# A change to a kernel

A Trainium2 kernel in raw Bass. Each change is traced through the code before it is run; then its result is given, and at the end why.

## The inputs

From the reference program:

~~~python
D_MODEL = 1024
BATCH = 1
SEQ = 512
DEPTH = 2
MIX_WIDTH = 2 * D_MODEL
RET_WIDTH = MIX_WIDTH // 4
SSD_WIDTH = MIX_WIDTH // 2
FOX_WIDTH = MIX_WIDTH // 4
RET_HEAD_DIM = 128
RET_HEADS = RET_WIDTH // RET_HEAD_DIM
SSD_HEAD_DIM = 64
SSD_HEADS = SSD_WIDTH // SSD_HEAD_DIM
SSD_GROUPS = 2
SSD_STATE = 128
CONV_K = 4
CONV_DIM = SSD_WIDTH + 2 * SSD_GROUPS * SSD_STATE
FOX_HEAD_DIM = 64
FOX_HEADS = FOX_WIDTH // FOX_HEAD_DIM
CHUNK = 128
Q_BLOCK = 128
ROPE_BASE = 10000.0
EPS = 1e-6
IN_SIZES = (RET_WIDTH, RET_WIDTH, RET_WIDTH, RET_WIDTH,
            CONV_DIM, SSD_HEADS, SSD_WIDTH,
            FOX_WIDTH, FOX_WIDTH, FOX_WIDTH, FOX_WIDTH,
            FOX_HEADS)
N_IN = sum(IN_SIZES)
IN_OFFSETS = tuple(int(v) for v in np.cumsum(IN_SIZES)[:-1])
D_MIX = D_MODEL
D_FF = 2816
NSA_HEADS = 8
NSA_KV_GROUPS = 2
NSA_HEAD_DIM = 64
NSA_GROUP_SIZE = NSA_HEADS // NSA_KV_GROUPS
NSA_OUT = NSA_HEADS * NSA_HEAD_DIM
NSA_KV_DIM = NSA_KV_GROUPS * NSA_HEAD_DIM
def setup_inputs(seed=0):
    out = dict(first_inputs(seed))
    for name, value in second_inputs(seed + 1).items():
        if name != "x":
            out[name + "_2"] = value
    return out
def setup_inputs(seed=0):
    import zlib
    import numpy as np
    out = dict(_drawn_inputs(seed))
    spreads = {}
    factors = {'norm_g': 5.457,
     'conv_b': 6.82,
     'd_skip': 114.6,
     'ssd_norm_g': 8.0,
     'b_forget': 3.563,
     'final_g': 2.686,
     'cmp_pe_2': 5.096,
     'gla_wa2_2': 3.189,
     'gla_ba_2': 8.0,
     'gla_norm_g_2': 7.535}
    for name, (base, spread) in spreads.items():
        noise = np.random.default_rng([zlib.crc32(name.encode()), seed]).standard_normal(out[name].shape)
        drawn = base * np.exp(spread * noise) if base else spread * noise
        out[name] = __import__('jax').numpy.asarray(drawn.astype(out[name].dtype))
    for name, factor in factors.items():
        out[name] = (out[name] * factor).astype(out[name].dtype)
    return out
~~~

## The kernel

This version passes the check below. Parts that the changes do not touch are left out, as marked.

~~~python
from collections import Counter
from contextlib import ExitStack
import numpy as np
import concourse.bass as bass
from concourse import mybir
from concourse.alu_op_type import AluOpType as ALU
F32 = mybir.dt.float32
F32R = mybir.dt.float32r
I32 = mybir.dt.int32
ACT = mybir.ActivationFunctionType
AX = mybir.AxisListType
P = 128
T = 512
NT = T // P
D = 1024
KD = D // P
DEPTH = 2
UC = 256
UNIT = KD * UC
SLOTS = 2
# ... lines 21 to 30 left out
FF = 2816
KF = FF // P
# ... lines 33 to 37 left out
ALPHA = (2.0 * DEPTH) ** 0.25
# ... lines 39 to 42 left out
P2N = 53
# ... lines 44 to 52 left out
def split3(ap, a):
    return ap.rearrange("p (a b) -> p a b", a=a)
def spread(ap, n):
    return ap.unsqueeze(2).broadcast_to([ap.shape[0], ap.shape[1], n])
def repeat(ap, n):
    return ap.unsqueeze(1).broadcast_to([ap.shape[0], n, ap.shape[1]])
class Stream:
    def __init__(self, loaded, high, low, offset=0):
        self.loaded, self.high, self.low, self.offset = loaded, high, low, offset
        self.units, self.freed = [], []
# ... lines 63 to 67 left out
    def slot(self, u):
        return (u + self.offset) % SLOTS
# ... lines 70 to 97 left out
def build(nc, dr, out):
    ctx = ExitStack()
    with ctx:
# ... lines 101 to 132 left out
        PS = ctx.enter_context(nc.psum_tensor("PS", [P, 8, 512], F32))
# ... lines 134 to 139 left out
        par = sb("par", P1N)
        X = split3(x_all[:, :], KD)
        XS = xs_all[:, :].rearrange("p (a k t) -> p a k t", a=2, k=KD)
        RAW = split3(w_raw[:, :], SLOTS)
        WP = w_parts[:, :].rearrange("p (s a n) -> p s a n", s=SLOTS, a=2)
# ... lines 145 to 156 left out
        class Arena:
            def __init__(self, name, n):
                phase[0].close()
                phase[0] = ExitStack()
                self.n, self.at = n, 0
                self.t = sb(f"{name}_buffers", n, stack=phase[0])
            def take(self, n):
                assert self.at + n <= self.n, self.at + n
                self.at += n
                return self.t[:, self.at - n:self.at]
            def parts(self, name, n):
                return sb(name, n, F32R, stack=phase[0])
# ... lines 169 to 348 left out
                def copy(s):
                    n = self.width(s)
                    dve.wait_ge(self.turned, s + 1)
                    if s >= 2:
                        dve.wait_ge(self.weighted, s - 1)
                    dve.tensor_copy(self.pt[:, s % 2, 0:n], PS[:, 6 + s % 2, 0:n]).then_inc(self.copied, 1)
# ... lines 355 to 442 left out
                def copy(s):
                    n = self.blocks(s) * P
                    act.wait_ge(self.turned, 2 * s + 2)
                    if s >= 2:
                        act.wait_ge(self.weighted, s - 1)
                    act.copy(self.pt[:, s % 2, 1, 0:n], PS[:, 5, 0:n]).then_inc(self.copied[1], 1)
# ... lines 449 to 467 left out
                def copy(s):
                    n = self.blocks(s) * P
                    dve.wait_ge(self.turned, 2 * s + 1)
                    if s >= 2:
                        dve.wait_ge(self.weighted, s - 1)
                    dve.tensor_copy(self.pt[:, s % 2, 0, 0:n], PS[:, 4, 0:n]).then_inc(self.copied[0], 1)
# ... lines 474 to 480 left out
        first = ExitStack()
# ... lines 482 to 484 left out
        M = split3(m_all[:, :], 16)
# ... lines 486 to 624 left out
                stream = Stream([sem(f"weights_loaded_{i}") for i in range(SLOTS)], sem("weights_rounded"),
                                sem("weights_lowered"), offset)
# ... lines 627 to 849 left out
        def scan_and_attend(block, l, streams, norm, after):
# ... lines 851 to 1268 left out
            def _(dve):
# ... lines 1270 to 1385 left out
                tiles = (NT - 1, 0, NT - 2, 1)
# ... lines 1387 to 1440 left out
        class LayerNorm:
# ... lines 1442 to 1582 left out
            def scalar(self, act, split=True):
                for k in range(KD):
# ... lines 1585 to 1588 left out
                    act.activation(X[:, k, :], X[:, k, :], ACT.Identity,
                                   bias=self.bias[:, k:k + 1]).then_inc(self.done, 1)
            def gpsimd(self, pool):
                for k in range(KD):
# ... lines 1593 to 1632 stand in the diff
                return self.product, self.product_count(u, PRODUCTS[FFN_UNITS[u][0]])
            def load_first(self, sp, n):
                sp.dma_start(RAW[:, self.slot(n), :], self.source(n)).then_inc(self.loaded[n], 16)
            def round_first(self, dve, n):
                dve.wait_ge(self.loaded[n], 16)
                dve.tensor_copy(WP[:, self.slot(n), 0, :], RAW[:, self.slot(n), :]).then_inc(self.high, 1)
            def lower_first(self, pool, n):
                self.lower(pool, n)
            def lower(self, pool, u):
                b, n = self.slot(u % 2), self.size(u)
                pool.wait_ge(self.high, self.cast_count(u))
                for at in range(0, n, LOWERED):
                    to = min(n, at + LOWERED)
                    last = pool.tensor_tensor(WP[:, b, 1, at:to], RAW[:, b, at:to], WP[:, b, 0, at:to].bitcast(F32),
                                              ALU.subtract)
                last.then_inc(self.low, 1)
# ... lines 1649 to 1682 stand in the diff
                def is_gate(u):
                    q = quad(u)
# ... lines 1685 to 1713 stand in the diff
                    def hidden_low(n, tile):
# ... lines 1715 to 1749 stand in the diff
                @block.tensor
                def _(pe):
                    def product(b, g, k, w, x, start, stop):
                        c = (g * KD + k) * P
                        return pe.matmul(PS[:, 2 * b + g, :], WP[:, slot(b), w, c:c + P], XS[:, x, k, :],
                                         start=start, stop=stop)
                    def unit(b):
                        for g in range(2):
                            for k in range(KD):
# ... lines 1759 to 1831 stand in the diff
                        if k < KD:
                            pe.wait_ge(before.high, k + 1)
                            for g in range(2):
                                for w in range(2):
                                    product(0, g, k, w, 0, k == 0 and w == 0, False)
                        if k:
                            pe.wait_ge(before.low, k)
                            for g in range(2):
                                last = product(0, g, k - 1, 0, 1, False, k == KD)
                                if k == KD:
                                    last.then_inc(self.product, 1)
                    for u in range(1, CONV):
                        pe.wait_ge(self.low, u + 1)
# ... lines 1845 to 1856 stand in the diff
                    def tile_unit(u):
                        act.wait_ge(*gated(u))
                        if u >= 2:
                            act.wait_ge(self.ready, u - 1)
# ... lines 1861 to 1883 stand in the diff
                            act.wait_ge(self.combined, 5 * (q - 2) + 4)
                        act.copy(firsts[:, q % 2, :], bank(q, 0)).then_inc(self.copied, 1)
                    def gate(at, source, sem_, value):
                        act.wait_ge(sem_, value)
# ... lines 1888 to 1920 stand in the diff
                def _(dve):
                    def cast(u):
                        n, b = self.size(u), slot(u % 2)
                        dve.wait_ge(self.loaded[u % 2], 16 * (u // 2 + 1))
                        dve.wait_ge(*self.finished_with(u - 2))
                        dve.tensor_copy(WP[:, b, 0, 0:n], RAW[:, b, 0:n]).then_inc(self.high, 1)
                    def tile_unit(u):
                        dve.wait_ge(self.activated, u + 1)
                        dve.wait_ge(*multiplied(u))
                        if u >= 2:
                            dve.wait_ge(self.hid_low, u - 1)
                        dve.tensor_tensor(pt[:, u % 2, :], PS[:, 2 * (u % 2) + 1, :], gs[:, u % 2, :],
                                          ALU.mult).then_inc(self.ready, 1)
                    def combine_x():
# ... lines 1935 to 1943 left out
                    def x_low(n):
                        dve.wait_ge(self.wide, n + 1)
                        dve.tensor_tensor(xt[:, 1, n], xc[:, n], xt[:, 0, n].bitcast(F32),
                                          ALU.subtract).then_inc(self.sums, 1)
                    def add_quarters(u, q):
                        b = slot(u % 2)
# ... lines 1950 to 1969 stand in the diff
                        z = q % 2
                        dve.wait_ge(self.copied, q + 1)
                        dve.wait_ge(*quad_product(q, 2))
                        dve.tensor_tensor(withouts[:, z, :], firsts[:, z, :], bank(q, 1), ALU.subtract).then_inc(self.combined, 1)
# ... lines 1974 to 1986 left out
                    def upper_right(q):
                        dve.wait_ge(*quad_product(q, 7))
                        dve.tensor_tensor(result(q)[:, 0, HALF:], withouts[:, q % 2, :], bank(q, 2),
                                          ALU.add).then_inc(self.combined, 1)
                    def by_gate(q, at, up, step, count, value):
# ... lines 1992 to 2067 stand in the diff
        def mixer_streams(l, offset):
            stream = Stream([sem(f"mix_weights_loaded_{i}") for i in range(SLOTS)], sem("mix_weights_rounded"),
                            sem("mix_weights_lowered"), offset)
            projected, evacuated = sem("mix_projected"), sem("mix_evacuated")
# ... lines 2072 to 2097 left out
        def mix_tokens(block, l, streams, before, mixing):
# ... lines 2099 to 2102 left out
            M = split3(mixed[:, :], 8)
# ... lines 2104 to 2106 left out
            def take(n):
                at[0] += n
                return room[:, at[0] - n:at[0]]
# ... lines 2110 to 2118 left out
            nm = take(64)
# ... lines 2120 to 2131 left out
            up = split3(over[:, 4864:5920], 2)
            pa, pb = over[:, 5920:6448], over[:, 6448:6976]
            b, kd, kt, qt = one, mag, lgt, e1
# ... lines 2135 to 2141 left out
            EARLY = dict(compressed=2, logits=3, gates=4, keys=5, values=6, k_turned=7)
# ... lines 2143 to 2167 left out
            parts = MixedParts()
# ... lines 2169 to 2176 left out
            def _(pool):
# ... lines 2178 to 2195 left out
                for t in range(2):
                    pool.wait_ge(evacuated, ju + t + 1)
                    src, w, bufs = up[:, t, :], 1, [pa, pb]
                    for n in range(2 + 2 * t):
# ... lines 2200 to 2202 left out
                        half = {(0, 0): 0, (0, 1): 1, (1, 2): 0, (1, 3): 1}.get((t, n))
# ... lines 2204 to 2675 left out
                    def prepare(m, b):
                        if m == KD - 1:
                            dve.wait_ge(projected, first + 6 + 2 * b)
                            after.round_first(dve, b)
# ... lines 2680 to 2812 left out
        ffn = under(own[4], FeedForward, 0, 0, 0, under(own[4], sem, "parameters2_loaded"))
# ... lines 2814 to 2850 left out
        for l in range(DEPTH):
            held.append(mixer_scope)
            last = l + 1 == DEPTH
            with nc.Block() as block:
                with scope_of_segment():
# ... lines 2856 to 2859 left out
                    ffn = FeedForward(l, 1, 0, None)
                    norm = output(block, ffn)
                if not last:
                    with scope_of_segment():
                        after = FeedForward(l + 1, 0, 0, sem("parameters2_loaded"))
                        norm = ffn.build(block, norm, after)
                        ffn = after
# ... lines 2867 to 2931 left out
    return dict(c0=c0, c1=c1, c2=c2, heads=heads, aug_q=aug_q.reshape(40, -1), aug_k=aug_k.reshape(40, -1))
def layout(a):
    def units(w, cols, n):
        L, K, _ = w.shape
        w = w[:, :, cols].reshape(L, K // P, P, len(cols) // n, n)
        return np.ascontiguousarray(w.transpose(0, 3, 2, 1, 4)).reshape(L, len(cols) // n, P, -1)
# ... lines 2938 to 2973 left out
    d["w_in2"] = units(w, cols, UC)
    d["w_gg"] = padded(np.concatenate([w[:, :, r(ga, 16)], np.zeros((DEPTH, D, 16), np.float32),
                                       w[:, :, r(gl, 24)]], axis=2), r(0, 56))
# ... lines 2977 to 2990 stand in the diff
    s[:, 0:64, 0:128] = a["cmp_w2_2"].transpose(0, 2, 1, 3).reshape(DEPTH, 64, 128)
    s[:, :, 128:160] = (a["cmp_pe_2"].reshape(DEPTH, 2, 2, CS, HD).transpose(0, 2, 4, 1, 3)
                        .reshape(DEPTH, P, 2 * CS))
# ... lines 2994 to 3002 left out
def kernel(**inputs):
# ... lines 3004 to 3008 left out
    dr = {k: nc.dram_tensor(f"in_{k}", v.shape, mybir.dt.from_np(v.dtype), kind="ExternalInput").ap()
# ... lines 3010 to 3015 left out
~~~

## The check

Each version is built for the chip and then run in the instruction-level simulator with its race detector on. The run must end, and the outputs must be finite and agree with the reference within bounds. A version can fail by a data race, a semaphore race, a deadlock, NaN or inf, wrong values, a read of memory that it has not written, or a refusal by the build. The simulator fills memory that was never written with NaN and refuses most reads of bytes that still belong to an earlier tile. The race detector takes semaphore waits and drains, with what follows from them, as order. Queue order serves between TensorE's matmuls and transposes, except in the row-tile case below; on another engine it does not order a compute instruction's write after an earlier compute instruction's read, whatever the distance. It also counts as data races, when nothing orders them, two engines on one PSUM bank and 32-partition quadrant, reads included; two matmuls from different row tiles of one tiling mode into one bank and quadrant; and two Pool instructions in which different Q7 cores both read or both write the same 16 partitions, the cores being counted from each operand's start partition. A wait on an engine's compute instruction covers its earlier compute instructions. Most reads of SBUF or PSUM bytes last written under another tensor's name are refused, padding included.

## Change 1, to the kernel above

~~~diff
--- before.py
+++ after.py
@@ -1593,40 +1593,49 @@
                     pool.wait_ge(self.done, k + 1)
                     pool.tensor_tensor(XS[:, 1, k, :], X[:, k, :], XS[:, 0, k, :].bitcast(F32),
                                        ALU.subtract).then_inc(self.low, 1)
-        CONV, PAIRS = 4, (KF - 4) // 2
-        CHUNKS = ((0, 6), (6, 8), (14, 8))
+        CONV = 6
+        PAIRS = (KF - CONV) // 2
+        QUADS = 2 * PAIRS
+        EARLY, FINAL = 4, 6
+        CHUNKS = (KF - FINAL) // EARLY
+        PARTIALS = CHUNKS * KD
         HALF, QUARTER = T // 2, KD // 2 * P
-        FFN_UNITS = ([("tile", n) for n in range(CONV)] + [("quad", n) for n in range(2)]
-                     + [("down", n) for n in range(4)] + [("quad", n) for n in range(2, 10)]
-                     + [("down", n) for n in range(4, 8)] + [("quad", n) for n in range(10, 18)]
-                     + [("down", n) for n in range(8, 12)])
+        SMALL = EARLY * P
+        FFN_UNITS = ([("tile", n) for n in range(CONV)] + [("quad", n) for n in range(QUADS)]
+                     + [("final", n) for n in range(KD // 2)])
         NU = len(FFN_UNITS)
-        PRODUCTS = dict(tile=2, quad=7, down=2)
+        PRODUCTS = dict(tile=2, quad=7, final=2)
+        def partials_with(u):
+            first = 2 * (u - (CONV - 2))
+            return (first, first + 1) if 0 <= first < PARTIALS else None
         class FeedForward:
             def __init__(self, l, half, offset, s_par):
                 self.l, self.half, self.offset, self.s_par = l, half, offset, s_par
                 nm = lambda x: sem(f"ffn{half}_{x}")
                 self.loaded = [nm("weights_loaded_0"), nm("weights_loaded_1")]
+                self.small_loaded = [nm("partial_loaded_0"), nm("partial_loaded_1")]
                 (self.high, self.low, self.product, self.activated, self.ready, self.hid_high, self.hid_low, self.added,
-                 self.sums, self.wide, self.copied, self.combined) = (nm(x) for x in (
-                     "weights_rounded", "weights_split", "product_done", "gate_activated", "hidden_ready", "hidden_rounded",
-                     "hidden_split", "residual_added", "sums_made_and_split", "sums_rounded", "first_product_copied",
-                     "outputs_combined"))
+                 self.sums, self.wide, self.copied, self.combined, self.small_high, self.small_low, self.partial) = (
+                     nm(x) for x in (
+                         "weights_rounded", "weights_split", "product_done", "gate_activated", "hidden_ready",
+                         "hidden_rounded", "hidden_split", "residual_added", "sums_made_and_split", "sums_rounded",
+                         "first_product_copied", "outputs_combined", "partial_weights_rounded", "partial_weights_split",
+                         "partial_product_done"))
             def slot(self, b):
                 return (b + self.offset) % 2
             def source(self, u):
                 kind, n = FFN_UNITS[u]
                 at = 2 * self.l + self.half
-                if kind == "down":
-                    return dr["w_d6"][at, n] if n < 4 else dr["w_d8"][at, n - 4]
+                if kind == "final":
+                    return dr["w_last"][at, n]
                 return dr["w_gu"][at * KF + n + (CONV if kind == "quad" else 0)]
             def size(self, u):
-                kind, n = FFN_UNITS[u]
-                return 2 * CHUNKS[n // 4][1] * P if kind == "down" else UNIT
+                return 2 * FINAL * P if FFN_UNITS[u][0] == "final" else UNIT
             def cast_count(self, u):
                 return sum(kind != "quad" for kind, _ in FFN_UNITS[:u + 1])
-            def split_count(self, u):
-                return sum(1 + (kind == "quad") for kind, _ in FFN_UNITS[:u + 1])
+            def raw_free(self, u):
+                kind, q = FFN_UNITS[u]
+                return (self.sums, 8 + 6 * q + 5) if kind == "quad" else (self.low, self.cast_count(u))
             def product_count(self, u, n):
                 return sum(PRODUCTS[kind] for kind, _ in FFN_UNITS[:u]) + n
             def finished_with(self, u):
@@ -1649,34 +1658,33 @@
             def norm(self, name):
                 ln_i = 0 if self.half == 0 else 2
                 gs, pt = self.gs, self.pt
-                return LayerNorm(name, (gs, pt[:, 0, :], pt[:, 1, :]), (0, 1), lambda m: (self.added, 2 * KD + m + 1),
+                return LayerNorm(name, (gs, pt[:, 0, :], pt[:, 1, :]), (0, 1), lambda m: (self.added, PARTIALS + m + 1),
                                  p2("ln_g")[:, ln_i * 8:ln_i * 8 + 8], p2("ln_b")[:, ln_i * 8:ln_i * 8 + 8])
             def build(self, block, before, after):
                 half, slot = self.half, self.slot
-                ar = Arena(f"ffn{half}", 4 * T + 6 * HALF + 4 * QUARTER)
+                ar = Arena(f"ffn{half}", 4 * T + 6 * HALF + 3 * QUARTER + 2 * SMALL)
                 self.gs, self.pt = gs, pt = split3(ar.take(2 * T), 2), split3(ar.take(2 * T), 2)
                 firsts, withouts, kept = (split3(ar.take(2 * HALF), 2) for _ in range(3))
-                sums = split3(ar.take(4 * QUARTER), 4)
+                sums = split3(ar.take(3 * QUARTER), 3)
+                small_raw = split3(ar.take(2 * SMALL), 2)
                 xt = ar.parts(f"x_combined_parts{half}", 8 * 4 * HALF).rearrange("p (a n k t) -> p a n k t", a=2, n=4, k=4)
-                more = ar.parts(f"sum_parts{half}", 2 * 2 * 3 * QUARTER).rearrange("p (s a n) -> p s a n", s=2, a=2)
-                hid_a = ar.parts(f"hidden_first_parts{half}", 4 * 2 * T).rearrange("p (k a t) -> p k a t", k=4, a=2)
+                small_parts = ar.parts(f"partial_parts{half}", 4 * SMALL).rearrange("p (s a n) -> p s a n", s=2, a=2)
+                hidden = ar.parts(f"hidden_parts{half}", 6 * 2 * T).rearrange("p (k a t) -> p k a t", k=6, a=2)
                 early = ExitStack()
                 xc = sb(f"x_combined{half}", 4 * 4 * HALF, stack=early)[:, :].rearrange("p (n k t) -> p n k t", n=4, k=4)
                 early.close()
-                hid_b = ar.parts(f"hidden_second_parts{half}", 4 * 2 * T).rearrange("p (k a t) -> p k a t", k=4, a=2)
+                more = ar.parts(f"sum_parts{half}", 2 * 2 * 3 * QUARTER).rearrange("p (s a n) -> p s a n", s=2, a=2)
                 ln = self.norm(f"ffn{half}_norm")
                 passes = ((0, 0), (0, 1), (1, 0))
                 units = range(NU)
-                def chunk_of(tile):
-                    return (tile >= CHUNKS[1][0]) + (tile >= CHUNKS[2][0])
                 def hid(a, tile):
-                    n = tile - CHUNKS[chunk_of(tile)][0]
-                    return (hid_a if n < 4 else hid_b)[:, n % 4, a, :]
+                    return hidden[:, tile % 6, a, :]
                 def tiles(d):
                     return CONV + 2 * d, CONV + 2 * d + 1
+                def kind_of(u):
+                    return FFN_UNITS[u][0] if 0 <= u < NU else "none"
                 def quad(u):
-                    kind, n = FFN_UNITS[u] if 0 <= u < NU else ("none", 0)
-                    return n if kind == "quad" else None
+                    return FFN_UNITS[u][1] if kind_of(u) == "quad" else None
                 def up_pair(u):
                     q = quad(u)
                     return q // 2 if q is not None and q % 2 else None
@@ -1685,29 +1693,34 @@
                     return q is not None and q % 2 == 0
                 def bank(q, n):
                     return PS[:, 3 * (q % 2) + n, 0:HALF]
-                unit_of = {n: u for u, (kind, n) in enumerate(FFN_UNITS) if kind == "quad"}
-                down_of = {n: u for u, (kind, n) in enumerate(FFN_UNITS) if kind == "down"}
+                def hidden_free(tile):
+                    return self.partial, KD * ((tile // 2 - 3) // 2 + 1)
                 gated = lambda u: (self.product, self.product_count(u, 1))
                 multiplied = lambda u: (self.product, self.product_count(u, 2))
-                quad_product = lambda q, n: (self.product, self.product_count(unit_of[q], n))
-                down_product = lambda c, m: (self.product, self.product_count(down_of[4 * c + m // 2], m % 2 + 1))
-                quads_added = lambda q, n: (self.sums, 8 + 4 * q + n)
-                sums_split = lambda q: (self.sums, 8 + 4 * q + 4)
-                rounded = lambda q, n: (self.wide, 4 + 3 * q + n)
-                first_split = lambda q: (self.low, self.split_count(unit_of[q]) - 1)
+                quad_product = lambda q, n: (self.product, self.product_count(CONV + q, n))
+                final_product = lambda m: (self.product, self.product_count(CONV + QUADS + m // 2, m % 2 + 1))
+                quad_sums = lambda q, n: (self.sums, 8 + 6 * q + n)
+                raw_rounded = lambda q: (self.wide, 4 + 2 * q + 1)
+                sums_rounded = lambda q: (self.wide, 4 + 2 * q + 2)
                 @block.sync
                 def _(sp):
+                    def send_small(d):
+                        if d >= 2:
+                            sp.wait_ge(self.small_low, d - 1)
+                        sp.dma_start(small_raw[:, d % 2, :], dr["w_part"][2 * self.l + half, d]).then_inc(
+                            self.small_loaded[d % 2], 16)
                     for u in range(2, NU):
-                        sp.wait_ge(self.low, self.split_count(u - 2))
-                        if quad(u - 2) is not None:
-                            sp.wait_ge(*quads_added(quad(u - 2), 3))
+                        sp.wait_ge(*self.raw_free(u - 2))
                         sp.dma_start(RAW[:, slot(u % 2), 0:self.size(u)], self.source(u)).then_inc(self.loaded[u % 2], 16)
-                        if u == 3 and half == 0:
-                            sp.wait_ge(*before.finished)
-                            sp.dma_start(par[:, 0:P2N], dr["par2"][self.l]).then_inc(self.s_par, 16)
+                        if u == 3:
+                            if half == 0:
+                                sp.wait_ge(*before.finished)
+                                sp.dma_start(par[:, 0:P2N], dr["par2"][self.l]).then_inc(self.s_par, 16)
+                        for d in partials_with(u - 1) or ():
+                            send_small(d)
                     if after:
                         for n in range(2):
-                            sp.wait_ge(self.low, self.split_count(NU - 2 + n))
+                            sp.wait_ge(*self.raw_free(NU - 2 + n))
                             after.load_first(sp, n)
                 @block.gpsimd
                 def _(pool):
@@ -1715,35 +1728,22 @@
                         pool.wait_ge(self.hid_high, n)
                         pool.tensor_tensor(hid(1, tile), pt[:, tile % 2, :], hid(0, tile).bitcast(F32),
                                            ALU.subtract).then_inc(self.hid_low, 1)
-                    def first_sum_low(u, q):
-                        pool.wait_ge(*rounded(q, 1))
-                        b = slot(u % 2)
-                        pool.tensor_tensor(WP[:, b, 1, 3 * QUARTER:], sums[:, 0, :], WP[:, b, 0, 3 * QUARTER:].bitcast(F32),
-                                           ALU.subtract).then_inc(self.low, 1)
-                    def quarters_low(u, q):
-                        pool.wait_ge(*rounded(q, 2))
-                        b = slot(u % 2)
-                        for n in range(3):
-                            at = slice(n * QUARTER, (n + 1) * QUARTER)
-                            last = pool.tensor_tensor(WP[:, b, 1, at], RAW[:, b, QUARTER + at.start:QUARTER + at.stop],
-                                                      WP[:, b, 0, at].bitcast(F32), ALU.subtract)
-                        last.then_inc(self.low, 1)
+                    def small_low(d):
+                        pool.wait_ge(self.small_high, d + 1)
+                        pool.tensor_tensor(small_parts[:, d % 2, 1, :], small_raw[:, d % 2, :],
+                                           small_parts[:, d % 2, 0, :].bitcast(F32), ALU.subtract).then_inc(self.small_low, 1)
                     before.gpsimd(pool)
                     for u in units:
-                        nxt = u + 1
-                        if u and u - 1 < CONV:
+                        if 0 < u <= CONV:
                             hidden_low(u, u - 1)
                         d = up_pair(u - 1)
                         if d is not None:
                             hidden_low(CONV + 2 * d + 1, tiles(d)[1])
-                        if quad(nxt) is not None:
-                            first_sum_low(nxt, quad(nxt))
-                        if d is not None:
                             hidden_low(CONV + 2 * d + 2, tiles(d)[0])
-                        if quad(nxt) is not None:
-                            quarters_low(nxt, quad(nxt))
-                        elif 1 < nxt < NU:
-                            self.lower(pool, nxt)
+                        if 1 < u + 1 < NU and kind_of(u + 1) != "quad":
+                            self.lower(pool, u + 1)
+                        for d in partials_with(u + 1) or ():
+                            small_low(d)
                     if after:
                         for n in range(2):
                             after.lower_first(pool, n)
@@ -1759,73 +1759,84 @@
                                 for n, (w, x) in enumerate(passes):
                                     last = product(b, g, k, w, x, k == 0 and n == 0, k == KD - 1 and n == 2)
                             last.then_inc(self.product, 1)
+                    def run_partial(d):
+                        c, m = divmod(d, KD)
+                        pe.wait_ge(self.small_low, d + 1)
+                        if d >= 2:
+                            pe.wait_ge(self.added, d - 1)
+                        for i in range(EARLY):
+                            k = (0, 1, 3, 2)[i] if c else i
+                            if m == 0 and i != 1:
+                                pe.wait_ge(self.hid_low, EARLY * c + max(i + 1, 2))
+                            for j, (w, x) in enumerate(passes):
+                                last = pe.matmul(PS[:, 6 + d % 2, :], small_parts[:, d % 2, w, k * P:(k + 1) * P],
+                                                 hid(x, EARLY * c + k), start=(i == j == 0), stop=(i == EARLY - 1 and j == 2))
+                        last.then_inc(self.partial, 1)
                     def run_quad(u, q):
                         b = slot(u % 2)
                         kept_quarters = lambda i: lambda a, k: WP[:, b, a, i * QUARTER + k * P:i * QUARTER + (k + 1) * P]
                         sum_quarters = lambda i: lambda a, k: more[:, b, a, i * QUARTER + k * P:i * QUARTER + (k + 1) * P]
-                        a22, a11, a12, s1 = (kept_quarters(i) for i in range(4))
+                        s1, a22, a11, a12 = (kept_quarters(i) for i in range(4))
                         s3, s2, s4 = (sum_quarters(i) for i in range(3))
                         part = lambda k0, t0: lambda a, k: XS[:, a, k0 + k, t0:t0 + HALF]
                         b11, b21, b22 = part(0, 0), part(4, 0), part(4, HALF)
                         n1, t2, n3, n4 = (lambda a, k, n=n: xt[:, a, n, k, :] for n in range(4))
+                        beside = partials_with(u)
                         def multiply(w, x, n, first):
                             for k in range(4):
                                 for i, (wa, xa) in enumerate(passes):
                                     last = pe.matmul(bank(q, n), w(wa, k), x(xa, k), start=(first and k == 0 and i == 0),
                                                      stop=(k == 3 and i == 2), skip_group_check=True)
                             last.then_inc(self.product, 1)
-                        pe.wait_ge(self.low, self.split_count(u))
+                        pe.wait_ge(*quad_sums(q, 5))
                         if q < 2:
                             pe.wait_ge(self.ready, CONV - 1 + q)
                         else:
                             d = (q - 2) // 2
                             pe.wait_ge(*((self.ready, CONV + 3 * d + 1) if q % 2 else (self.activated, CONV + 3 * d + 1)))
                         multiply(a11, b11, 0, True)
-                        pe.wait_ge(*sums_split(q))
+                        pe.wait_ge(*quad_sums(q, 6))
                         if q >= 2:
                             pe.wait_ge(self.combined, 5 * (q - 2) + 4)
-                        if q in (3, 11):
-                            pe.wait_ge(self.added, 8 * (q // 8) + 7)
                         multiply(s2, t2, 1, True)
                         if q == 0:
                             pe.wait_ge(self.ready, CONV)
                         if q >= 2:
                             pe.wait_ge(self.combined, 5 * (q - 2) + 5)
-                        if q in (3, 11):
-                            pe.wait_ge(self.added, 8 * (q // 8) + 8)
                         multiply(s1, n1, 2, True)
+                        if beside:
+                            run_partial(beside[0])
                         pe.wait_ge(self.combined, 5 * q + 1)
                         multiply(s3, n3, 1, False)
                         pe.wait_ge(self.copied, q + 1)
                         multiply(a12, b21, 0, False)
+                        if beside:
+                            run_partial(beside[1])
                         pe.wait_ge(self.combined, 5 * q + 2)
                         multiply(a22, n4, 1, False)
                         pe.wait_ge(self.combined, 5 * q + 3)
                         multiply(s4, b22, 2, False)
-                    def run_down(u, n):
-                        b, c = slot(u % 2), n // 4
-                        first, kt = CHUNKS[c]
-                        done = first + kt
-                        q = (1, 9, 17)[c]
-                        pe.wait_ge(self.low, self.split_count(u))
+                    def run_final(u, n):
+                        b, kt = slot(u % 2), FINAL
+                        pe.wait_ge(self.low, self.cast_count(u))
                         for e in range(2):
-                            m = 2 * (n % 4) + e
+                            m = 2 * n + e
                             if m < 2:
-                                pe.wait_ge(self.combined, 5 * q + 4 + m)
+                                pe.wait_ge(self.combined, 5 * (QUADS - 1) + 4 + m)
                             else:
-                                pe.wait_ge(self.added, 8 * c + m - 1)
+                                pe.wait_ge(self.added, PARTIALS + m - 1)
                             for i in range(kt):
                                 k = i if i < kt - 2 else 2 * kt - 3 - i
                                 if m == 0 and i in (0, kt - 2, kt - 1):
-                                    pe.wait_ge(self.hid_low, done - 2 + max(0, i - kt + 3))
-                                if c == 2 and m == KD - 1 and i == 5:
+                                    pe.wait_ge(self.hid_low, KF - 2 + max(0, i - kt + 3))
+                                if m == KD - 1 and i == 4:
                                     ln.first_sums(pe)
                                 for j, (w, x) in enumerate(passes):
                                     at = (e * kt + k) * P
-                                    last = pe.matmul(PS[:, 4 + m % 2, :], WP[:, b, w, at:at + P], hid(x, first + k),
+                                    last = pe.matmul(PS[:, 4 + m % 2, :], WP[:, b, w, at:at + P], hid(x, KF - FINAL + k),
                                                      start=(i == j == 0), stop=(i == kt - 1 and j == 2))
                             last.then_inc(self.product, 1)
-                            if c == 2 and m == 2:
+                            if m == 2:
                                 ln.spread_shift(pe)
                     pe.wait_ge(self.low, 1)
                     for k in range(KD + 1):
@@ -1845,12 +1856,14 @@
                         if u >= 2:
                             pe.wait_ge(self.ready, u - 1)
                         unit(u % 2)
+                        for d in partials_with(u) or ():
+                            run_partial(d)
                     for u in range(CONV, NU):
                         kind, n = FFN_UNITS[u]
                         if kind == "quad":
                             run_quad(u, n)
                         else:
-                            run_down(u, n)
+                            run_final(u, n)
                     ln.last_sums(pe, 4)
                 @block.scalar
                 def _(act):
@@ -1861,23 +1874,25 @@
                         act.activation(gs[:, u % 2, :], PS[:, 2 * (u % 2), :], ACT.Silu).then_inc(self.activated, 1)
                     def hidden_high(count, tile):
                         act.wait_ge(self.ready, count)
-                        if chunk_of(tile):
-                            act.wait_ge(*down_product(chunk_of(tile) - 1, KD - 1))
+                        if tile >= 6:
+                            act.wait_ge(*hidden_free(tile))
                         act.copy(hid(0, tile), pt[:, tile % 2, :]).then_inc(self.hid_high, 1)
                     def x_high(n):
                         act.wait_ge(self.sums, n + 1)
                         act.copy(xt[:, 0, n], xc[:, n]).then_inc(self.wide, 1)
-                    def first_sum_high(u, q):
+                    def raw_high(u, q):
+                        b = slot(u % 2)
                         act.wait_ge(*self.finished_with(u - 2))
-                        act.wait_ge(*quads_added(q, 1))
-                        act.copy(WP[:, slot(u % 2), 0, 3 * QUARTER:], sums[:, 0, :]).then_inc(self.wide, 1)
-                    def quarters_high(u):
-                        b = slot(u % 2)
-                        act.wait_ge(self.loaded[u % 2], 16 * (u // 2 + 1))
-                        act.copy(WP[:, b, 0, 0:3 * QUARTER], RAW[:, b, QUARTER:]).then_inc(self.wide, 1)
+                        act.wait_ge(*quad_sums(q, 2))
+                        act.copy(WP[:, b, 0, :], RAW[:, b, :]).then_inc(self.wide, 1)
                     def sums_high(u, q):
-                        act.wait_ge(*quads_added(q, 3))
-                        act.copy(split3(more[:, slot(u % 2), 0, :], 3), sums[:, 1:4, :]).then_inc(self.wide, 1)
+                        act.wait_ge(*quad_sums(q, 4))
+                        act.copy(split3(more[:, slot(u % 2), 0, :], 3), sums).then_inc(self.wide, 1)
+                    def small_high(d):
+                        act.wait_ge(self.small_loaded[d % 2], 16 * (d // 2 + 1))
+                        if d >= 2:
+                            act.wait_ge(self.partial, d - 1)
+                        act.copy(small_parts[:, d % 2, 0, :], small_raw[:, d % 2, :]).then_inc(self.small_high, 1)
                     def copy_first(q):
                         act.wait_ge(*quad_product(q, 1))
                         if q >= 2:
@@ -1888,33 +1903,35 @@
                         act.activation(at, source, ACT.Silu).then_inc(self.activated, 1)
                     before.scalar(act)
                     for u in units:
-                        nxt, q = u + 1, quad(u)
-                        if u < CONV:
+                        q, coming = quad(u), partials_with(u + 1)
+                        if u < CONV - 1:
                             tile_unit(u)
                             hidden_high(u + 1, u)
-                            if u == 0:
-                                x_high(0)
-                                x_high(1)
-                            if u == 1:
-                                x_high(2)
-                                x_high(3)
+                            if u in (1, 2):
+                                x_high(2 * u - 2)
+                                x_high(2 * u - 1)
+                        if is_gate(u - 1):
+                            gate(gs[:, 0, HALF:], gs[:, 0, HALF:], self.combined, 5 * quad(u - 1) + 5)
                         d = up_pair(u - 1)
                         if d is not None:
                             hidden_high(CONV + 3 * d + 2, tiles(d)[1])
-                        if quad(nxt) is not None:
-                            first_sum_high(nxt, quad(nxt))
-                            quarters_high(nxt)
-                        if d is not None:
                             hidden_high(CONV + 3 * d + 3, tiles(d)[0])
-                        if is_gate(u - 1):
-                            gate(gs[:, 0, HALF:], gs[:, 0, HALF:], self.combined, 5 * quad(u - 1) + 5)
                         if q is not None:
                             copy_first(q)
-                        if quad(nxt) is not None:
-                            sums_high(nxt, quad(nxt))
+                        if quad(u + 1) is not None:
+                            raw_high(u + 1, quad(u + 1))
+                            sums_high(u + 1, quad(u + 1))
+                        if u == CONV - 1:
+                            tile_unit(u)
+                            hidden_high(u + 1, u)
+                        if coming:
+                            small_high(coming[0])
                         if is_gate(u):
                             act.wait_ge(self.ready, CONV + 3 * (q // 2))
                             gate(gs[:, 0, 0:HALF], bank(q, 0), *quad_product(q, 5))
+                        if coming:
+                            small_high(coming[1])
+                        if is_gate(u):
                             gate(gs[:, 1, :], gs[:, 1, :], self.combined, 5 * q + 4)
                     ln.square(act)
                 @block.vector
@@ -1950,20 +1967,25 @@
                         quarters = split3(RAW[:, b, :], 4)
                         dve.wait_ge(self.loaded[u % 2], 16 * (u // 2 + 1))
                         if q:
-                            dve.wait_ge(*first_split(q - 1))
-                            dve.wait_ge(*rounded(q - 1, 3))
-                            dve.wait_ge(*sums_split(q - 1))
-                        dve.tensor_tensor(sums[:, 0:2, :], quarters[:, 1:3, :], repeat(quarters[:, 0, :], 2),
+                            dve.wait_ge(*quad_sums(q - 1, 6))
+                        dve.tensor_tensor(sums[:, 0, :], quarters[:, 0, :], quarters[:, 2, :], ALU.add).then_inc(self.sums, 1)
+                        dve.wait_ge(*quad_sums(q, 1))
+                        dve.tensor_tensor(quarters[:, 0, :], quarters[:, 0, :], quarters[:, 1, :],
                                           ALU.add).then_inc(self.sums, 1)
-                        dve.wait_ge(*quads_added(q, 1))
-                        dve.tensor_tensor(sums[:, 2, :], sums[:, 0, :], quarters[:, 2, :], ALU.add).then_inc(self.sums, 1)
-                        dve.wait_ge(*quads_added(q, 2))
-                        dve.tensor_tensor(sums[:, 3, :], sums[:, 2, :], quarters[:, 3, :], ALU.add).then_inc(self.sums, 1)
+                        dve.wait_ge(*quad_sums(q, 2))
+                        dve.tensor_tensor(sums[:, 1, :], quarters[:, 0, :], quarters[:, 2, :], ALU.add).then_inc(self.sums, 1)
+                        dve.wait_ge(*quad_sums(q, 3))
+                        dve.tensor_tensor(sums[:, 2, :], sums[:, 1, :], quarters[:, 3, :], ALU.add).then_inc(self.sums, 1)
+                    def raw_low(u, q):
+                        b = slot(u % 2)
+                        dve.wait_ge(*raw_rounded(q))
+                        dve.tensor_tensor(WP[:, b, 1, :], RAW[:, b, :], WP[:, b, 0, :].bitcast(F32),
+                                          ALU.subtract).then_inc(self.sums, 1)
                     def sums_low(u, q):
                         b = slot(u % 2)
-                        dve.wait_ge(*rounded(q, 3))
-                        dve.tensor_tensor(split3(more[:, b, 1, :], 3), sums[:, 1:4, :],
-                                          split3(more[:, b, 0, :], 3).bitcast(F32), ALU.subtract).then_inc(self.sums, 1)
+                        dve.wait_ge(*sums_rounded(q))
+                        dve.tensor_tensor(split3(more[:, b, 1, :], 3), sums, split3(more[:, b, 0, :], 3).bitcast(F32),
+                                          ALU.subtract).then_inc(self.sums, 1)
                     def result(q):
                         return pt if q % 2 else gs
                     def take_off(q):
@@ -1992,76 +2014,70 @@
                         dve.wait_ge(self.activated, CONV + 3 * (q // 2) + step)
                         dve.wait_ge(count, value)
                         dve.tensor_tensor(at(pt), up, at(gs), ALU.mult).then_inc(self.ready, 1)
-                    def add_partial(n, e):
-                        c, m = n // 4, 2 * (n % 4) + e
-                        dve.wait_ge(*down_product(c, m))
+                    def add_partial(d):
+                        c, m = divmod(d, KD)
+                        dve.wait_ge(self.partial, d + 1)
                         if c:
-                            dve.wait_ge(self.added, m + 1)
-                        dve.scalar_tensor_tensor(X[:, m, :], PS[:, 4 + m % 2, :], 0.5 / ALPHA, X[:, m, :],
+                            dve.wait_ge(self.added, d - KD + 1)
+                        dve.scalar_tensor_tensor(X[:, m, :], PS[:, 6 + d % 2, :], 0.5 / ALPHA, X[:, m, :],
                                                  ALU.mult, ALU.add).then_inc(self.added, 1)
+                    left, right, whole = (lambda t: t[:, 0, 0:HALF]), (lambda t: t[:, 0, HALF:]), (lambda t: t[:, 1, :])
                     before.vector(dve)
-                    for u in range(NU - 4):
-                        kind, n = FFN_UNITS[u]
-                        q = quad(u)
+                    for u in range(CONV + QUADS):
+                        q, beside = quad(u), partials_with(u)
                         if quad(u - 1) is not None:
                             p = quad(u - 1)
                             upper_right(p)
                             if p % 2:
-                                right = lambda t: t[:, 0, HALF:]
                                 by_gate(p, right, right(pt), 3, self.combined, 5 * p + 5)
-                        if u and quad(u + 1) is None:
+                        if u and kind_of(u + 1) != "quad":
                             cast(u + 1)
-                        if kind == "tile":
-                            if u == 1:
-                                combine_x()
-                            tile_unit(u)
-                            if u == 1:
-                                for n in range(4):
-                                    x_low(n)
+                        if u == 1:
+                            combine_x()
+                        if u in (2, 3):
+                            x_low(2 * u - 4)
+                            x_low(2 * u - 3)
+                        if quad(u + 1) is not None:
+                            add_quarters(u + 1, quad(u + 1))
                         if q is not None:
                             take_off(q)
                         if quad(u + 1) is not None:
+                            raw_low(u + 1, quad(u + 1))
                             sums_low(u + 1, quad(u + 1))
+                        if u < CONV:
+                            tile_unit(u)
+                        if beside:
+                            add_partial(beside[0])
                         if q is not None:
                             lower_right(q)
                             if q % 2:
-                                left = lambda t: t[:, 0, 0:HALF]
                                 by_gate(q, left, bank(q, 0), 1, *quad_product(q, 5))
-                        if kind == "down":
-                            add_partial(n, 0)
-                        if quad(u + 2) is not None:
-                            add_quarters(u + 2, quad(u + 2))
+                        if beside:
+                            add_partial(beside[1])
                         if q is not None:
                             lower_left(q)
                             if q % 2:
-                                whole = lambda t: t[:, 1, :]
                                 by_gate(q, whole, pt[:, 1, :], 2, self.combined, 5 * q + 4)
-                        if kind == "down":
-                            add_partial(n, 1)
-                    upper_right(17)
-                    right = lambda t: t[:, 0, HALF:]
-                    by_gate(17, right, right(pt), 3, self.combined, 5 * 17 + 5)
+                    final_quad = QUADS - 1
+                    upper_right(final_quad)
+                    by_gate(final_quad, right, right(pt), 3, self.combined, 5 * final_quad + 5)
                     cast(NU - 3)
                     if half == 0:
                         dve.wait_ge(self.s_par, 16)
-                    dve.wait_ge(self.added, 16)
+                    dve.wait_ge(self.added, PARTIALS)
                     def evacuate(m):
-                        dve.wait_ge(*down_product(2, m))
+                        dve.wait_ge(*final_product(m))
                         dve.scalar_tensor_tensor(X[:, m, :], PS[:, 4 + m % 2, :], 0.5, X[:, m, :],
                                                  ALU.mult, ALU.add).then_inc(self.added, 1)
-                    def prepare(m):
-                        if m == 1:
-                            cast(NU - 2)
-                        if m == 3:
-                            cast(NU - 1)
                     def following(m):
                         if m == KD - 1 and after:
-                            dve.wait_ge(*down_product(2, 5))
+                            dve.wait_ge(*final_product(KD - 3))
                             after.round_first(dve, 0)
                     def following_last(m):
-                        prepare(m)
+                        if m in (1, 3):
+                            cast(NU - 2 + m // 2)
                         if m == KD - 1 and after:
-                            dve.wait_ge(*down_product(2, 7))
+                            dve.wait_ge(*final_product(KD - 1))
                             after.round_first(dve, 1)
                     ln.gather(dve, evacuate, following, following_last)
                 return ln
@@ -2977,14 +2993,16 @@
     d["w_out2"] = units(a["w_out_2"], r(0, D), UC)
     wg, wu = (a[n].reshape(2 * DEPTH, D, FF) for n in ("ffn_wg_2", "ffn_wu_2"))
     gate, up = units(wg, r(0, FF), P), units(wu, r(0, FF), P)
-    tiles = np.stack([gate[:, 0:4], up[:, 0:4]], axis=3).reshape(2 * DEPTH, 4, P, 2 * D)
-    turned = lambda t: t[:, 4:].reshape(2 * DEPTH, -1, 2, P, D)[:, :, ::-1].transpose(0, 1, 3, 2, 4)
-    quads = np.stack([turned(gate), turned(up)], axis=2).reshape(2 * DEPTH, KF - 4, P, 2 * D)
+    n_conv = 6
+    tiles = np.stack([gate[:, :n_conv], up[:, :n_conv]], axis=3).reshape(2 * DEPTH, n_conv, P, 2 * D)
+    turned = lambda t: t[:, n_conv:].reshape(2 * DEPTH, -1, 2, P, D)[:, :, ::-1].transpose(0, 1, 3, 2, 4)
+    quads = np.stack([turned(gate), turned(up)], axis=2).reshape(2 * DEPTH, KF - n_conv, P, 2 * D)
     d["w_gu"] = np.concatenate([tiles, quads], axis=1).reshape(2 * DEPTH * KF, P, 2 * D)
-    down = units(a["ffn_wd_2"].reshape(2 * DEPTH, FF, D), r(0, D), P).reshape(2 * DEPTH, 4, 2, P, KF, P)
-    down = down.transpose(0, 1, 3, 2, 4, 5)
-    d["w_d6"] = down[:, :, :, :, 0:6].reshape(2 * DEPTH, 4, P, -1)
-    d["w_d8"] = np.concatenate([down[:, :, :, :, 6:14], down[:, :, :, :, 14:22]], axis=1).reshape(2 * DEPTH, 8, P, -1)
+    down = units(a["ffn_wd_2"].reshape(2 * DEPTH, FF, D), r(0, D), P).reshape(2 * DEPTH, KD, P, KF, P)
+    d["w_part"] = (down[:, :, :, 0:16].reshape(2 * DEPTH, KD, P, 4, 4 * P).transpose(0, 3, 1, 2, 4)
+                   .reshape(2 * DEPTH, 4 * KD, P, 4 * P))
+    d["w_last"] = (down[:, :, :, 16:].reshape(2 * DEPTH, KD // 2, 2, P, 6, P).transpose(0, 1, 3, 2, 4, 5)
+                   .reshape(2 * DEPTH, KD // 2, P, -1))
     d["w_c1"] = (a["cmp_w1_2"].reshape(DEPTH, 2, 2, CS, HD, HD).transpose(0, 2, 4, 1, 3, 5)
                  .reshape(DEPTH, P, -1))
     s = np.zeros((DEPTH, P, 576), np.float32)
~~~

### Trace

1. Hunks in order.
 - Constants: CONV=6, PAIRS=8, QUADS=16, PARTIALS=4*8=32, SMALL=512, NU=6+16+4=26. `partials_with(u)` gives (0,1) at u=4 up to (30,31) at u=19.
 - Five semaphores are new: two `small_loaded`, `small_high`, `small_low`, `partial`. `raw_free` replaces `split_count`.
 - `build`: `sums` shrinks to 3 quarters; `small_raw`, `small_parts` and a six-tile ring `hidden` are new; `more` now overlays `xc`.
 - SP: partial weights are loaded. Pool: the quad splits go, `small_low` comes.
 - PE: `run_partial` on banks 6 and 7; `run_final` on banks 4 and 5.
 - ACT: `raw_high`, `small_high`. DVE: `add_quarters` works in place, `raw_low`, `add_partial(d)`.
 - Host: `w_part` and `w_last` replace `w_d6` and `w_d8`.

2. Space. The arena goes from 5632 to 2048+1536+1536+1024=6144 floats. Parts before: 8192+6144+4096+4096=22528; after: 8192+2048+6144+6144=22528. Growth is 2 KiB per partition. `xc` (4096 floats) lies inside the span that `more` (6144) takes. The limit and the other allocations are left out.

3. Host layouts. `down` is (L, m, p, k, col). `w_part` becomes (L, c, m, P, 4*128), index d=8c+m, matching `divmod(d, KD)` and the [P,512] tile. `w_last` becomes (L, 4, P, e, k, col), 1536 wide, matching `at = (e * kt + k) * P`. `turned` starts at tile 6, and `source` adds CONV=6. All agree.

4. Strassen operands. The old sums were q0+q1 (s1), q0+q2 (s3), s1+q2 (s2), s2+q3 (s4). The new code puts q0+q2 in sums[0], overwrites q0 with q0+q1, then forms s2 in sums[1] and s4 in sums[2]. WP order `s1, a22, a11, a12` equals RAW quarters 0 to 3, and `more` order `s3, s2, s4` equals sums 0 to 2.

5. Is the in-place write of q0 ordered after the read by sums[0]? `dve.wait_ge(*quad_sums(q, 1))` stands between them. ACT's full RAW copy waits `quad_sums(q, 2)`, after the overwrite and, through DVE's wait, after the load. Later DVE instructions only read RAW.

6. Counter `sums`: combine_x's visible users imply 4, x_low adds 4 at u=2 and 3, then each quad adds 4+1+1=6. `8 + 6 * q + n` is right for q=0 (9..14) and q=15 (99..104). `wide`: 4, then two per quad, so raw is 4+2q+1 and sums is 4+2q+2. ACT's x_high calls at u=1 and 2 precede raw_high at u=5.

7. Reuse of RAW, WP, `more`, `sums`. SP reloads a quad's slot after `sums` 8+6q+5, which is raw_low, hence after ACT's raw_high and DVE's sums. ACT waits `finished_with(u - 2)` before WP and `more`; DVE's low writes follow ACT's. `sums` is rewritten after `quad_sums(q - 1, 6)`, which follows sums_high. Writing `more` over `xc` first happens at ACT u=5 after `sums` ≥ 12, behind every read of xc. PE reads of `more` wait for 6 of that quad.

8. `low` now counts only tile and final units: 6+4=10. SP at u=2 waits 1, at u=7 waits 6; PE finals wait 7 to 10. `cast` at DVE u=1..4 covers units 2..5, u=21 covers 22, then 23, 24 and 25 by `cast(NU - 3)` and `NU - 2 + m // 2` at m=1 and 3.

9. Small pipeline. SP at u=5 sends d=0,1. ACT at u=3 rounds them, Pool at u=3 splits them, PE at u=4 uses them. d=2: SP waits small_low 1, ACT waits partial 1, PE waits small_low 3 and added 1. Bytes of small_raw are freed by small_low, behind ACT's read; small_parts by partial. One DMA is in flight per `small_loaded` semaphore, since the next in that slot waits for small_low, so counts of 16 are unambiguous.

10. Banks 6 and 7. Tiles use 0..3, quads 0..5, finals 4..5. Run d waits `added` ≥ d-1, which is add_partial(d-2), the same bank's reader. Earlier users of 6 and 7 on ACT or DVE precede `hid_high` and `ready` in those queues, and PE waited for `ready` and for Pool's `hid_low`, which follows `hid_high`. The Trainium skill treats a bank and quadrant as the collision unit, and neighbouring runs are on different banks.

11. Hidden ring. Tile t overwrites t-6, in chunk (t-6)//4. `KD * ((tile // 2 - 3) // 2 + 1)` gives 8 for tile 6, 16 for 10, 24 for 14, 32 for 20: all equal to the end of that chunk. Pool's low write follows hid_high.
 Middle trip, chunk 1 at u=8: PE needs hid_low 6, 7 (tile 7), 8 (tile 6), with k order 0,1,3,2, matching Pool's order 7 then 6. Chunk 2 at u=12 needs 10, 11, 12, again matching. Final: waits 20, 21, 22 with k order ending 5, 4, i.e. tiles 21, 20.

12. Could step u=8 lock? PE partial(8) needs hidden_high of tiles 7 and 6, which ACT does first at u=8 after `partial` ≥ 8; d=7 ran in PE u=7. small_low(8) and (9) are in Pool u=7; ACT's small_high(9) needs partial 8, which PE u=7 gives without waiting for ACT's later work. At u=8 ACT's small_high(10) waits partial 9, and small_high(11) waits partial 10, which follows product 5. PE needs take_off and copy_first before that, and both come earlier on their engines.
 DVE at u=8: upper_right(1), by_gate for its right half, add_quarters, take_off, raw_low, sums_low, add_partial(8), lower_right, add_partial(9), lower_left. PE asks combined 5q+1 before partial(9) and 5q+2 after. The bodies of lower_right and lower_left are left out, but no printed wait closes a cycle.

13. Step u=5: ACT does raw_high(6), sums_high(6), then tile_unit(5); DVE does raw_low(6), sums_low(6), then tile_unit(5). raw_high waits unit 4's product, which needs only earlier steps. No cycle. q=0 and 1 wait ready 5 and 6 for banks 0..5, freeing tiles 4 and 5.

14. X accumulation. DVE writes X[m] first at u=4; combine_x's reads are behind x_high and x_low waits, and Pool's reads are behind `before.low`. Later rounds wait `added` ≥ d-7, the write eight earlier. The end waits `PARTIALS`, and norm counts `PARTIALS + m + 1`. The scale by ALPHA between 0.5/ALPHA and 0.5 is not printed, and neither factor changes.

15. Final unit: m<2 waits combined 79 and 80, the last reads of banks 4 and 5; m≥2 waits `PARTIALS + m - 1`, evacuate(m-2). NU stays even, so the slots handed to `after` are 0 and 1 as `final_product` 5 and 7 release them. `EARLY` in mix_tokens is local to that function.

16. Operands: Pool touches SBUF only, matmuls take F32R parts from 128 partitions into one bank, and DVE reads one PSUM input. All legal.

17. No fault was found. The riskiest new access is the hidden ring overwrite, closed by `act.wait_ge(*hidden_free(tile))`; the residual risk is the unprinted DVE bodies and the space and semaphore limits. The forecast is a pass.

Verdict before the run: it passes the check (chance of passing: 77 in 100).

### Result

The version passed the check. It also gave the right result on a Trainium2 chip.

## Why change 1 passed

A near version failed with a data race:

~~~text
RaceCondition: Single-core race (core 0)
READ(hidden_parts0) without proper synchronization with prior op WRITE(hidden_parts0) which is Pool instruction #361, but this READ is only synchronized with Pool instructions through #359.
Prior Instruction I-9446 :  PL TensorTensor wait:S[ffn0_hidden_rounded_of_1]>=4 out=[dt.float32r@hidden_parts0_set+3584:[[6144, 128], [1, 512]]] in=[dt.float32@ffn0_buffers_set+1536:[[6144, 128], [1, 512]], dt.float32@hidden_parts0_set+3072:[[6144, 128], [1, 512]]] op=AluOpType.subtract  update:S[ffn0_hidden_split_of_1]++1
[cut]
~~~

From that version to this one:

~~~diff
--- before.py
+++ after.py
@@ -1766,7 +1766,7 @@
                             pe.wait_ge(self.added, d - 1)
                         for i in range(EARLY):
-                            k = (0, 1, 3, 2)[i]
-                            if m == 0 and i:
-                                pe.wait_ge(self.hid_low, EARLY * c + i + 1)
+                            k = (0, 1, 3, 2)[i] if c else i
+                            if m == 0 and i != 1:
+                                pe.wait_ge(self.hid_low, EARLY * c + max(i + 1, 2))
                             for j, (w, x) in enumerate(passes):
                                 last = pe.matmul(PS[:, 6 + d % 2, :], small_parts[:, d % 2, w, k * P:(k + 1) * P],
~~~

The change could most easily have broken at PE's first use of each chunk. There it must read each hidden tile only after the `hid_low` count that the tile's own split reaches.

Pool splits the convolution tiles ascending (`hidden_low(u, u - 1)`), but each quad pair odd tile first (`tiles(d)[1]`, then `tiles(d)[0]`). For the last two tiles of a chunk `run_partial` follows both with `k = (0, 1, 3, 2)[i] if c else i`; for the first two it waits at i=0 for both splits. Chunk 0 reads tile 2 after `hid_low` 3 and tile 3 after 4. Chunk 1 reads tile 7 after 7 and tile 6 after 8.

The near version used `(0, 1, 3, 2)[i]` in chunk 0 too. At i=2 it waited for 3, which is tile 2's split, and read tile 3. The message names that write: offset 3584 is 3*1024+512, tile 3's low half, with `ffn0_hidden_rounded` at 4. PE was ordered only through #359, likely `small_low(0)`, awaited by `self.small_low, d + 1`; Pool issues it before tile 3's split.

The near version's missing wait at i=0 was likely harmless: the small-weight wait already covers the first two tiles of every chunk.

The rule, that a wait count covers only increments up to that count, comes from the code and the message.

The trace in hindsight. The forecast was right. Step 11 decided it: its `hid_low` counts 6, 7, 8 for chunk 1 and 10, 11, 12 for chunk 2, its ring counts 8, 16, 24, 32 and its final waits 20, 21, 22 recount correctly. Step 11 did not run chunk 0, the one chunk split wholly in ascending order (waits 2, 3, 4) and the near version's failure. Step 10 on earlier users of banks 6 and 7, step 12 on `lower_right` and `lower_left`, step 14 on `combine_x` and the scale, and step 2 on the space limit rested on left-out lines. The pass settles those doubts for the simulator and build; the correct chip result supports them there.

To carry over. When a consumer reads items in a permuted order behind one counting semaphore, run the producer's order for every group, the first included, and match each read item to the count that its own write reaches.
